# A change to a kernel

A Trainium2 kernel in raw Bass. Each change is traced through the code before it is run; then its result is given, and at the end why.

## The inputs

From the reference program:

~~~python
D_MODEL = 1024
BATCH = 1
SEQ = 512
DEPTH = 2
CHUNK = 64
N_MIXERS = 2
EPS = 1e-6
MLA_HEADS = 8
QK_NOPE = 128
QK_ROPE = 64
V_HEAD = 128
Q_LORA = 384
KV_LORA = 256
ROPE_THETA = 10000.0
Q_BLOCK = 128
SSM_WIDTH = D_MODEL
SSM_GROUP = 16
SSM_GROUPS = SSM_WIDTH // SSM_GROUP
SSM_STATE = 64
DT_MIN = 1e-3
DT_MAX = 1e-1
D_FF = 2816
CONV_W = 3
N_MLA_LAYERS = (DEPTH + 1) // 2
N_SSM_LAYERS = DEPTH // 2
kernel_name = "hybrid_mla_s5_convffn_stream_encoder"
~~~

The reference program's inputs, by name, type and shape:

~~~text
x: float32 [1, 512, 1024]
positions: int32 [1, 512]
mla_w_a: float32 [1, 1024, 704]
mla_g_q: float32 [1, 384]
mla_g_kv: float32 [1, 256]
mla_w_uq: float32 [1, 384, 1536]
mla_w_ukv: float32 [1, 256, 2048]
mla_w_o: float32 [1, 1024, 1024]
ssm_w_in: float32 [1, 1024, 1024]
ssm_lambda_re: float32 [1, 64, 64]
ssm_lambda_im: float32 [1, 64, 64]
ssm_log_dt: float32 [1, 64]
ssm_b_re: float32 [1, 64, 64, 16]
ssm_b_im: float32 [1, 64, 64, 16]
ssm_c_re: float32 [1, 64, 16, 64]
ssm_c_im: float32 [1, 64, 16, 64]
ssm_d: float32 [1, 1024]
ssm_w_glu: float32 [1, 1024, 2048]
ffn_w_up: float32 [2, 1024, 5632]
ffn_conv_w: float32 [2, 3, 5632]
ffn_conv_b: float32 [2, 5632]
ffn_w_down: float32 [2, 2816, 1024]
g_mix: float32 [2, 1024]
g_ffn: float32 [2, 1024]
g_final: float32 [1024]
~~~

## The kernel

This version passes the check below. Parts that the changes do not touch are left out, as marked.

~~~python
from contextlib import ExitStack
import numpy as np
import concourse.bass as bass
from concourse import mybir
P = 128
D, S, DEPTH = 1024, 512, 2
KD = D // P
TT = S // P
EPS = 1e-6
CHUNK = 64
HEADS, NOPE, ROPE, VH = 8, 128, 64, 128
Q_LORA, KV_LORA = 384, 256
# ... lines 13 to 18 left out
G, PS, C = 64, 64, 16
NQ = G // 2
LQ = S // 64
NK = S // LQ
NJ = KD
GJ = 2 * NQ // NJ
QJ = GJ // 2
# ... lines 26 to 41 left out
for _l in range(DEPTH):
    if _l == 1:
        PHASES += [("win", 8, 8), ("glu", 16, 8)]
    for _t, (_f0, _n) in enumerate(THIRDS):
# ... lines 46 to 59 left out
ROW_W = KD // 2
# ... lines 61 to 72 left out
UNIT_READ = {}
# ... lines 74 to 109 left out
NORMS = ["x", "kv", "q", "n_wo", "n_dn02", "n_glu", "n_dn12"]
# ... lines 111 to 118 left out
for _b in FFN0:
# ... lines 120 to 124 left out
    for _o in OPS_AT[_b]:
        if _o % MAT_OPS == MAT_OPS // 2 - 1:
            SPILL_AT[_b + 5] = ("O", _o // MAT_OPS)
# ... lines 128 to 137 left out
TURN_AT = {_b: _n for _n, _b in enumerate([FIRST[_p] + _c for _p in ("dn00", "dn01") for _c in range(1, 7)])}
assert len(TURN_AT) == 2 * len(TURN_PIECES) and all(any(_o % 3 == 0 for _o in OPS_AT[_b]) for _b in TURN_AT)
def build(nc, d):
    ctx = ExitStack()
    with ctx:
        base = [(nc.sbuf_base + 63) // 64 * 64]
        def place(name, shape, dt, at):
            size = 4 * int(np.prod(shape[1:]))
            assert at + size <= nc.sbuf_usable_end, (name, at + size - nc.sbuf_usable_end)
            t = nc.alloc_sbuf_tensor_at(name, list(shape), dt, offset=at)
            return t, (at + size + 31) // 32 * 32
# ... lines 149 to 151 left out
        def sem(name):
            return ctx.enter_context(nc.semaphore(name))
# ... lines 154 to 169 left out
        diag_at = base[0]
        DIAG = keep("DIAG", [P, TT, P])
        IDENT = keep("IDENT", [P, P])
# ... lines 173 to 185 left out
        MASK = keep("MASK", [P, C])
# ... lines 187 to 189 left out
        A0 = base[0]
        V, at = place("V", [P, TT, HEADS * VH], F32, g_at)
        QRS, at = place("QRS", [P, HEADS, S], FR, at)
        KH, at = place("KH", [P, HEADS, S], FR, A0)
        KL, at = place("KL", [P, HEADS, S], FR, at)
        q_at = at
        QH, at = place("QH", [P, HEADS, S], FR, at)
        ql_at = at
        QL, at = place("QL", [P, HEADS, S], FR, at)
        KR1, at = place("KR1", [P, S], FR, at)
        KR2 = [None, None]
        KR2[0], at = place("KR2E", [P, S], FR, at)
        KR2[1], at = place("KR2O", [P, S], FR, at)
        PR_ = [None] * TT
        PR_[TT - 1], attn_end = place("P3", [P, S], F32, at)
        FIRST_CHUNKS, _ = place("FIRST_CHUNKS", [P, S], F32, attn_end - 2048)
        PT = [None, None]
        PT[1], _ = place("PT1", [P, TT, S], F32, stat_at)
        CT = [None, None]
        for i in range(2):
            CT[i], _ = place(f"CT{i}", [P, S], F32, q_at + 2048 * (6 + i))
        FB, _ = place("FB", [P, S], F32, q_at + 2048 * 5)
        SSKV, _ = place("SSKV", [P, S], F32, q_at + 2048 * 4)
        RAWR = [place(f"RAWR{i}", [P, S], F32, ah_at + 2048 * (5 + i))[0] for i in range(3)]
        TMP, COS, SIN = (place(n, [P, S], F32, al_at + 2048 * (5 + i))[0] for i, n in enumerate(("TMP", "COS", "SIN")))
        SWAPPED = (TMP, SQ[0])
        POSI, at = place("POSI", [P, P], I32, ql_at)
        NSIN, at = place("NSIN", [P, P], F32, at)
        POSF, at = place("POSF", [P, P], F32, at)
        KANG, at = place("KANG", [P, P], F32, at)
        TRIG = [None, None]
# ... lines 221 to 227 stand in the diff
        Z, CV = [None, None], [None, None]
        for i in range(2):
            Z[i], at = place(f"Z{i}", [P, S + 2], F32, at)
            CV[i], at = place(f"CV{i}", [P, S], F32, at)
        SG, at = place("SG", [P, S], F32, at)
        HH, at = place("HH", [P, S], F32, at)
        WDH, end = place("WDH", [P, 2, NROW * S], FR, A0)
        WDL, end = place("WDL", [P, 2, NROW * S], FR, end)
        assert end <= f0
        TP, end = place("TP", [P, KD * TT, P], F32, at)
        XT, _ = place("XT", [P, KD * TT, P], F32, end)
        YT, end = place("YT", [P, TT, D], F32, g_at)
        OT, _ = place("OT", [P, TT, D], F32, end)
        GF, _ = place("GF", [P, D], F32, x_at)
        OO = [None, None]
        for i in (1, 0):
            OO[i], at = place(f"OO{i}", [P, 2, QJ, C, LQ], F32, at)
        TA, at = place("TA", [P, QJ, C, LQ], F32, at)
        TB, at = place("TB", [P, QJ, C, LQ], F32, at)
        at = max(at, attn_end)
        PWR, at = place("PWR", [P, NQ, LQ + 1], F32, at)
        PWI, at = place("PWI", [P, NQ, LQ + 1], F32, at)
        CRE, at = place("CRE", [P, NQ, C], F32, at)
        CIN, at = place("CIN", [P, NQ, C], F32, at)
        bbr_at = at
        BBR, at = place("BBR", [P, NQ, C], F32, at)
        BBI, at = place("BBI", [P, NQ, C], F32, at)
        BBK, at = place("BBK", [P, 2, QJ, 2 * C], F32, at)
        gm_at = at
        PT[0], _ = place("PT0", [P, TT, S], F32, gm_at)
        for i in range(TT - 1):
            PR_[i], _ = place(f"P{i}", [P, (i + 1) * P], F32, gm_at + 2048 * (i + 1))
        GM, at = place("GM", [P, 2, QJ, C, LQ], F32, at)
        BRE, _ = place("BRE", [P, NQ, C], F32, gm_at)
# ... lines 262 to 267 stand in the diff
        TM, O2 = [None] * NJ, [None] * NJ
        at = f0
        for i in range(2):
            TM[i], at = place(f"TM{i}", [P, 2 * QJ, C * LQ], F32, at)
            O2[i], at = place(f"O2{i}", [P, 2, QJ, C * LQ], F32, at)
        TM[3], O2[3] = TM[0], O2[0]
        for j in (5, 7):
            TM[j], _ = place(f"TM{j}", [P, 2 * QJ, C * LQ], F32, A0 + 4096 * (j - 5))
            O2[j], _ = place(f"O2{j}", [P, 2, QJ, C * LQ], F32, A0 + 4096 * (j - 4))
        for j in (2, 4, 6):
            TM[j], _ = place(f"TM{j}", [P, 2 * QJ, C * LQ], F32, ah_at + 2048 * j)
            O2[j], _ = place(f"O2{j}", [P, 2, QJ, C * LQ], F32, al_at + 2048 * j)
        for i in range(3):
            U2[i], at = place(f"U2{i}", [P, 2 * QJ, NK], F32, at)
        for i in range(2):
            XR[i], at = place(f"XR{i}", [P, QJ, NK + 1], F32, at)
            XI[i], at = place(f"XI{i}", [P, QJ, NK + 1], F32, at)
            UB[i], at = place(f"UB{i}", [P, LQ, NK], F32, at)
            Y2[i], at = place(f"Y2{i}", [P, 2 * QJ, NK], F32, at)
            YB[i], at = place(f"YB{i}", [P, LQ, NK], F32, at)
            RT[i], at = place(f"RT{i}", [P, QJ, NK], F32, at)
        SA, at = place("SA", [P, 2, QJ * NK], F32, at)
        SB, at = place("SB", [P, 2, QJ * NK], F32, at)
        SE, at = place("SE", [P, 2, QJ * NK], F32, at)
        VAL, _ = place("VAL", [P, S], F32, A0)
# ... lines 293 to 298 stand in the diff
        YD = nc.dram_tensor("yd_scratch", (NJ, P, LQ, NK), F32, kind="Internal").ap()
        s_raw = [sem(f"raw{i}_loaded") for i in range(RW)]
        s_hi, s_lo, s_mm, s_ev = sem("w_hi"), sem("w_lo"), sem("block_done"), sem("bank_read")
        s_rawh, s_hih, s_loh = [sem("raw0_half"), sem("raw1_half")], sem("w_hi_half"), sem("w_lo_half")
        s_thi, s_act = sem("tile_hi"), sem("tile_lo")
        s_sq, s_ss = sem("squared"), sem("sq_summed")
        s_st, s_std, s_dg, s_bc, s_rstd = sem("stat"), sem("std"), sem("diag"), sem("bcast"), sem("rstd")
        s_x = [sem(f"x{k}_loaded") for k in range(KD)]
        s_par, s_tab, s_pos, s_const = sem("gain_loaded"), sem("tables_loaded"), sem("pos_loaded"), sem("const_made")
        s_sml, s_ang, s_trig = sem("lambda_loaded"), sem("angles"), sem("trig")
        s_ra, s_cs, s_tdw, s_tdr = sem("rotary_angles"), sem("rotary_trig"), sem("trig_written"), sem("trig_spread")
        s_tv, s_fb, s_un, s_uh = sem("latent_squares"), sem("factor_copied"), sem("unit_done"), sem("unit_hi")
        s_read = {"kq": sem("kq_read"), "v": sem("v_read"), "r": sem("rope_read")}
        s_rq, s_rh, s_qr = sem("rope_turned"), sem("rope_hi"), sem("rope_halves")
        s_fc, s_mk, s_qx = sem("first_chunks_loaded"), sem("mask_rows"), [sem(f"QX{i}_copied") for i in range(4)]
        s_den, s_b, s_bb, s_neg = sem("ssm_den"), sem("B_loaded"), sem("B_made"), sem("C_negated")
        s_swp = [sem("even_halves_swapped"), sem("odd_halves_swapped")]
        s_sc, s_mx, s_p, s_pn, s_pt, s_ptc, s_pv = (sem(n) for n in (
# ... lines 317 to 323 stand in the diff
        s_rt, s_E, s_X, s_Y, s_g = sem("RT"), sem("E"), sem("states"), sem("Y"), sem("gelu")
        s_yw, s_yr = [sem("even_yd_written"), sem("odd_yd_written")], [sem("YB0_loaded"), sem("YB1_loaded")]
        s_sig = sem("sigmoid")
        s_tp, s_xt, s_gf, s_lr, s_lx = (sem(n) for n in (
            "x_blocks_turned", "x_rows_loaded", "gain_rows_loaded", "last_row_half", "last_x_half"))
        s_ra2, s_rb, s_rs, s_rc, s_wg = (sem(n) for n in ("row_sums", "row_bias", "row_std", "row_factor", "rows_weighted"))
        s_fin, s_of, s_out = sem("final"), sem("first_half_scaled"), sem("out_written")
        SPARE = {FIRST["glu"] + 3: KD - 2, FIRST["glu"] + 4: KD - 4}
        def rows_part(t, b):
            c = b - ROWS
            n = UNITS["dn12"] * P
            return t[:, c // ROW_W, n * (c % ROW_W):n * (c % ROW_W) + n]
        def w_hi(b):
            if b >= ROWS:
                return rows_part(WDH, b)
            if b in SPARE:
                return GH[:, SPARE[b]:SPARE[b] + 2, :].rearrange("p a s -> p (a s)")
            return WH[b % RH][:]
        def w_lo(b):
            if b >= ROWS:
                return rows_part(WDL, b)
            if b in SPARE:
                return GL[:, SPARE[b]:SPARE[b] + 2, :].rearrange("p a s -> p (a s)")
            return WL[b % RH][:]
        COLUMN_TILES = (slice(0, 64), slice(64, 128))
        ACC, BIAS = SM, MX
        LAST_ROWS = (BANK[NBLOCKS - 1], 6)
        WIDE, QUARTER = (slice(0, S), slice(S, D)), (slice(S, S + S // 2), slice(S + S // 2, D))
# ... lines 352 to 355 left out
        HALF_W = (slice(0, 4 * P), slice(4 * P, 8 * P))
        block = ctx.enter_context(nc.Block())
        def gain(kind, k):
            g0 = {"mix0": 0, "mix1": KD, "ffn0": 2 * KD, "ffn1": 3 * KD,
                  "q": 4 * KD, "kv": 4 * KD + KQ}[kind]
# ... lines 361 to 363 left out
        def cmaj(dram):
            return bass.AP(dram.tensor, dram.offset, [[NK, P], [C * LQ * NK, GJ], [1, NK]])
        @block.sync
        def _(sp):
# ... lines 368 to 394 left out
            for t, n in ((IDENT, "ident"), (CONV, "conv"), (DCOL, "dcol")):
# ... lines 396 to 402 left out
            def spill(j):
                sp.wait_ge(s_O, j + 1)
# ... lines 405 to 408 left out
            def tables():
                for n, t in enumerate((TRIG[0], TRIG[1], NSIN)):
# ... lines 411 to 430 left out
            def rope_copy(h):
                rows = slice(64 * (h % 2), 64 * (h % 2) + 64)
# ... lines 433 to 436 left out
                sp.dma_start(QX[h % 4][rows, :].bitcast(F32), QRS[rows, h, :].bitcast(F32)).then_inc(s_qx[h % 4], 16)
            ROPE_COPY_AT = {FIRST["wo"]: (1,), FIRST["wo"] + 1: (2, 3, 4, 5), FIRST["wo"] + 2: (6, 7)}
            for b in range(4, FIRST["win"] + 4):
# ... lines 440 to 450 left out
                if b in SPILL_AT:
                    what, j = SPILL_AT[b]
                    if what == "O":
# ... lines 454 to 461 left out
            def lags_in(j):
# ... lines 463 to 465 left out
                sp.dma_start(TM[j][:], bass.AP(k.tensor, k.offset, [[C * LQ, P], [C * LQ * P, GJ], [1, C * LQ]])
# ... lines 467 to 497 left out
        def _(act):
            act_ = nc.scalar.activation
            def hi(b):
# ... lines 501 to 512 left out
                act_(w_hi(b)[:, :n], RAW[b % RW][:, :n], ACT.Copy).then_inc(s_hi, 1)
# ... lines 514 to 533 left out
            def latent_hi(b, j):
                act.wait_ge(s_ev, WA_READ[b])
                act_(AH[:, b, :], CT[j][:], ACT.Copy).then_inc(s_thi, 1)
            def factor(norm, dst):
                act.wait_ge(s_bc, NORMS.index(norm) + 1)
                act_(dst[:], bank[3][:], ACT.Copy).then_inc(s_fb, 1)
            def hi_half(b, h):
                act.wait_ge((s_rawh if h == 0 else s_raw)[b], 16)
                act_(WH[b][:, HALF_W[h]], RAW[b][:, HALF_W[h]], ACT.Copy).then_inc(s_hih if h == 0 else s_hi, 1)
# ... lines 543 to 585 left out
            act_(NSIN[:], TRIG[1][:], ACT.Copy, scale=-1.0).then_inc(s_cs, 1)
            for n, t in enumerate((sm["cs"], sm["sn"])):
                act.wait_ge(s_ang, n + 2)
                act_(t[:], t[:], ACT.Sin).then_inc(s_trig, 1)
            def unit_hi(u):
                kind, i = unit_kind(u)
                act.wait_ge(s_un, u + 1)
                src = bank[UNIT_BANK[u]][:]
                if kind == "k":
                    act_(KH[:, i, :], src, ACT.Copy).then_inc(s_uh, 1)
                elif kind == "n":
                    act_(QH[:, i, :], src, ACT.Copy).then_inc(s_uh, 1)
                elif kind == "v":
                    b, t = i // TT, i % TT
                    act_(V[:, t, 512 * b:512 * b + 512], src, ACT.Copy).then_inc(s_read["v"], 1)
                else:
                    if i >= 2:
                        act.wait_ge(s_qr, i - 1)
                    act_(RAWR[(i + 1) % 3][:], src, ACT.Copy).then_inc(s_read["r"], 1)
            def key_rope_hi():
                act.wait_ge(s_rq, 1)
                act_(KR1[:], RAWR[0][:], ACT.Copy).then_inc(s_rh, 1)
            def rope_hi(r, parts=(0, 1)):
                act.wait_ge(s_rq, r + 2)
                t = RAWR[(r + 1) % 3]
                if 0 in parts:
                    act_(QRS[0:64, 2 * r, :], t[0:64, :], ACT.Copy)
                if 1 in parts:
                    act_(QRS[64:128, 2 * r + 1, :], t[64:128, :], ACT.Copy).then_inc(s_rh, 1)
# ... lines 615 to 640 left out
            act_(CIN[:], CIN[:], ACT.Copy, scale=-1.0).then_inc(s_neg, 1)
# ... lines 642 to 656 left out
            def pt_copy(n):
# ... lines 658 to 661 left out
                act_(PT[h % 2][:, 0:qb + 1, qb * P:(qb + 1) * P],
                     bank[5 + n % 3][:, 0:(qb + 1) * P].rearrange("p (a b) -> p a b", a=qb + 1),
                     ACT.Copy).then_inc(s_ptc, 1)
            def o_hi(h):
                act.wait_ge(s_pv, h + 1)
                act_(AH[:, h, :], bank[h % 2][:], ACT.Copy).then_inc(s_thi, 1)
            def hi_part(b, h):
                act.wait_ge(s_raw[b % RW], 16 * (b // RW + 1))
                act.wait_ge(s_un, UNIT_END[b - RH])
                m = act_(WH[b % RH][:, HALF_W[h]], RAW[b % RW][:, HALF_W[h]], ACT.Copy)
# ... lines 672 to 694 left out
                if n == 4 * HEADS + 1:
                    o_hi(HEADS - 2)
            o_hi(HEADS - 1)
            act.wait_ge(s_tab, 16 * 3)
            def next_tile(key, kind, j, b):
                act.wait_ge(s_ev, nth(b))
                act_(GH[:, j, :], X[:, j, :], ACT.Identity, scale=gain(kind, j)).then_inc(s_thi, 1)
                square(X[:, j, :], SQ[j % 2], key, j)
            for j, b in enumerate(span("wo")):
                act.wait_ge(s_mm, nth(b))
                if j < KD - 1:
                    hi(b + RH)
                next_tile("n_wo", "ffn0", j, b)
            hi(FIRST["up00"] + RH - 1)
            def block_rows(j):
                if j >= 1:
                    act.wait_ge(s_et, j)
                for r, t in enumerate((BBR, BBI)):
                    for gi in range(2):
                        rows = slice(64 * gi, 64 * gi + 64)
                        m = act_(BBK[rows, r, :, C * gi:C * gi + C], t[rows, QJ * j:QJ * j + QJ, :], ACT.Copy)
# ... lines 716 to 723 stand in the diff
                     ACT.Copy).then_inc(s_etc, 1)
            def lags_out(j):
                act.wait_ge(s_etc, j + 1)
                act.wait_ge(s_k0, j + 2)
                if j >= 1:
                    act.wait_ge(s_kw, 16 * j)
                strip = KP[:]
                lags = bass.AP(strip.tensor, LQ - 1, [[C * (2 * LQ - 1), P], [-1, LQ], [2 * LQ - 1, C], [1, LQ]])
                act_(KT[:].rearrange("p t (c s) -> p t c s", s=LQ), lags, ACT.Copy).then_inc(s_kt, 1)
            def matrices_of(b):
                if b in MAT_AT:
                    matrices_out(MAT_AT[b])
                    if MAT_AT[b] + 1 < NJ:
                        block_rows(MAT_AT[b] + 1)
                if b - 1 in MAT_AT:
                    lags_out(MAT_AT[b - 1])
            def ffn(l, done):
                std(done[0])
                if l == 0:
                    act.wait_ge(s_bb, 1)
                    act.wait_ge(s_k0, 1)
                    block_rows(0)
                for t, (f0_, n) in enumerate(THIRDS):
# ... lines 747 to 750 left out
                    def hid(i):
                        act.wait_ge(s_h, h0 + i + 1)
                        act_(AH[:, i, :], HH[:], ACT.Copy).then_inc(s_thi, 1)
# ... lines 754 to 780 left out
                    for j, b in enumerate(span(f"dn{l}{t}")):
# ... lines 782 to 801 left out
            def decay(j):
# ... lines 803 to 806 left out
                act_(RT[j % 2][:, :, 1:], small["r8"][:, QJ * j:QJ * j + QJ].unsqueeze(2).broadcast_to(
                    [P, QJ, NK - 1]), ACT.Copy).then_inc(s_rt, 1)
            def gelu(j):
# ... lines 810 to 812 left out
                for gi in range(2):
                    m = act_(Y2[j % 2][:, gi::2, :], bank[4 + 2 * (j % 2) + gi][:, 0:QJ * NK].rearrange(
                        "p (a k) -> p a k", k=NK), ACT.Gelu_apprx_tanh)
# ... lines 816 to 822 left out
            def u_in(j):
# ... lines 824 to 826 left out
                nc.scalar.dma_start(U2[j % 3][:], cmaj(UD[j])).then_inc(s_ur[j % 3], 16)
# ... lines 828 to 832 left out
            def y_tile(j):
                act.wait_ge(s_yr[j % 2], 16 * (j // 2 + 1))
                act_(AH[:, j, :], YB[j % 2][:].rearrange("p s k -> p (s k)"), ACT.Copy).then_inc(s_thi, 1)
# ... lines 836 to 898 left out
        def _(dve):
# ... lines 900 to 907 left out
            def add_square(key, j, ss=None, first=False):
# ... lines 909 to 913 left out
                else:
                    dve.wait_ge(s_ss, n)
                    v.tensor_tensor(ss[:], ss[:], SQ[j % 2][:], ALU.add).then_inc(s_ss, 1)
            def rstd_cols(norm, col):
# ... lines 918 to 924 left out
                for t in range(TT):
                    m = v.tensor_scalar(DIAG[:, t, :], IDENT[:], col[:, t:t + 1], None, ALU.mult)
# ... lines 927 to 939 left out
            def rotary_angles(dst, cosine):
                v.tensor_scalar(KANG[:], POSF[:], 1.0 / TWO_PI, 0.25 if cosine else 0.0, ALU.mult, ALU.add)
                v.drain()
                v.tensor_scalar(KANG[:], KANG[:], MAGIC, MAGIC, ALU.add, ALU.subtract)
                v.drain()
                src = POSF
                for part in (PI_1, PI_2, PI_3):
                    v.scalar_tensor_tensor(out=dst[:], in0=KANG[:], scalar=-part, in1=src[:], op0=ALU.mult, op1=ALU.add)
                    v.drain()
                    src = dst
                if cosine:
                    v.tensor_scalar(dst[:], dst[:], np.pi / 2, None, ALU.add)
# ... lines 952 to 988 left out
            def mean_square(norm):
                c0 = TT * NORMS.index(norm)
                dve.wait_ge(s_st, NORMS.index(norm) + 1)
                v.tensor_tensor(MSQ[:], bank[2][:, c0:c0 + TT], RX[:], ALU.mult)
# ... lines 993 to 995 left out
            v.tensor_tensor(SSKV[:], SQ[0][:], SQ[1][:], ALU.add).then_inc(s_ss, 2)
# ... lines 997 to 1018 left out
            v.tensor_tensor(SS[:], SS[:], SQ[0][:], ALU.add).then_inc(s_ss, 1)
# ... lines 1020 to 1025 left out
            def unit_lo(u):
                kind, i = unit_kind(u)
                hi_, lo_ = (KH, KL) if kind == "k" else (QH, QL)
# ... lines 1029 to 1031 left out
            def turned(k, parts=(0, 1, 2)):
# ... lines 1033 to 1038 left out
                if 2 in parts:
                    v.drain()
                    v.tensor_tensor(RAWR[k % 3][:], RAWR[k % 3][:], t[:], ALU.add).then_inc(s_rq, 1)
            def key_rope_lo():
                dve.wait_ge(s_rh, 1)
                for i, rows in enumerate((slice(0, 64), slice(64, 128))):
                    m = v.tensor_tensor(KR2[i][rows, :], RAWR[0][rows, :], KR1[rows, :].bitcast(F32), ALU.subtract)
                m.then_inc(s_qr, 1)
            def rope_lo(r, parts=(0, 1)):
                t = RAWR[(r + 1) % 3]
                dve.wait_ge(s_rh, r + 2)
                for i in parts:
                    rows, other = (slice(0, 64), slice(64, 128)) if i == 0 else (slice(64, 128), slice(0, 64))
                    m = v.tensor_tensor(QRS[other, 2 * r + i, :], t[rows, :], QRS[rows, 2 * r + i, :].bitcast(F32),
# ... lines 1053 to 1132 left out
                    lo_part(FIRST["wo"], n - 14)
                if n in (18, 19):
                    rope_lo(3, (n - 18,))
                if n in (21, 22):
                    lo_part(FIRST["wo"] + 1, n - 21)
                if n in (25, 26):
                    lo_part(FIRST["wo"] + 2, n - 25)
                if n >= 12 and n % 4 == 0:
                    o_lo((n - 12) // 4)
            o_lo(HEADS - 2)
            o_lo(HEADS - 1)
            for p in range(2):
                v.memset(Z[p][:, 0:2], 0.0)
            v.memset(KP[:], 0.0)
            v.memset(BBK[:], 0.0)
            v.drain().then_inc(s_k0, 1)
            def next_tile(key, kind, j, first=False):
                dve.wait_ge(s_thi, TILE0[key] + j + 1)
                v.scalar_tensor_tensor(out=GL[:, j, :], in0=X[:, j, :], scalar=gain(kind, j),
                                       in1=GH[:, j, :].bitcast(F32), op0=ALU.mult,
                                       op1=ALU.subtract).then_inc(s_act, 1)
# ... lines 1154 to 1159 stand in the diff
                qs = slice(QJ * j, QJ * j + QJ)
                if o < 6:
                    pr, pi = (t[:, qs, 1:LQ + 1] for t in (PWR, PWI))
                    cr, ci = CRE, CIN
                else:
                    pr, pi = (t[:, qs, LQ - 1::-1] for t in (PWR, PWI))
                    cr, ci = BBR, BBI
                pr, pi = (x.unsqueeze(2).broadcast_to(sh) for x in (pr, pi))
                cr, ci = (x[:, qs, :].unsqueeze(3).broadcast_to(sh) for x in (cr, ci))
                if i == 0:
                    dve.wait_ge(s_pw, 1)
# ... lines 1171 to 1176 stand in the diff
                    v.tensor_tensor(TB[:], pi, ci, ALU.mult)
                elif o == 2:
                    v.drain()
                    if j >= 2:
                        dve.wait_ge(s_et, j - 1)
                        dve.wait_ge(s_ow, 16 * (j - 1))
                    v.tensor_tensor(OO[j % 2][:, 0], TA[:], TB[:], ALU.add)
                elif o == 3:
                    v.tensor_tensor(TA[:], pr, ci, ALU.mult)
                elif o == 4:
                    v.tensor_tensor(TB[:], pi, cr, ALU.mult)
                elif o == 5:
                    v.drain()
                    v.tensor_tensor(OO[j % 2][:, 1], TA[:], TB[:], ALU.subtract).then_inc(s_O, 1)
                elif o == 6:
                    v.tensor_tensor(TA[:], pr, cr, ALU.mult)
                elif o == 7:
# ... lines 1194 to 1201 stand in the diff
                elif o == 10:
# ... lines 1203 to 1209 stand in the diff
                ta, tb = (t[:].rearrange("p q c s -> p (q c s)").rearrange("p (n c) -> p n c", c=C) for t in (TA, TB))
                dve.wait_ge(s_b, 16 * 2)
                v.drain()
                v.tensor_tensor(ta, cr, BRE[:] if real else BIM[:], ALU.mult)
                v.tensor_tensor(tb, ci, BIM[:] if real else BRE[:], ALU.mult)
                v.drain()
                m = v.tensor_tensor((BBR if real else BBI)[:], ta, tb, ALU.subtract if real else ALU.add)
                if not real:
                    m.then_inc(s_bb, 1)
            def turn_op(i):
                c, o = divmod(i, 2)
                n, q0, nq = TURN_PIECES[c]
                sl, ks = slice(q0, q0 + nq), slice(1, n)
                ta, tb = (t[:].rearrange("p q c s -> p (q c s)")[:, 0:nq * (n - 1)].rearrange("p (q k) -> p q k", k=n - 1)
                          for t in (TA, TB))
                wr, wi = (t[:, sl, n:n + 1].broadcast_to([P, nq, n - 1]) for t in (WC, WS))
                if i == 0:
                    dve.wait_ge(s_wk, 1)
                v.drain()
                v.tensor_tensor(ta, (WC if o == 0 else WS)[:, sl, ks], wr, ALU.mult)
                v.tensor_tensor(tb, (WS if o == 0 else WC)[:, sl, ks], wi, ALU.mult)
                v.drain()
                m = v.tensor_tensor((WC if o == 0 else WS)[:, sl, n + 1:2 * n], ta, tb, ALU.subtract if o == 0 else ALU.add)
                if i == 2 * len(TURN_PIECES) - 1:
                    m.then_inc(s_wcs, 1)
            def lag0(j):
                dve.wait_ge(s_et, j + 1)
                if j >= 1:
                    dve.wait_ge(s_kt, j)
                v.scalar_tensor_tensor(out=KP[:, :, LQ - 1], in0=MASK[:], scalar=DCOL[:, j:j + 1],
                                       in1=bank[2][:, 0:C], op0=ALU.mult, op1=ALU.add).then_inc(s_k0, 1)
# ... lines 1241 to 1249 left out
            for j, b in enumerate(span("wo")):
# ... lines 1251 to 1257 left out
            def ffn(l, done):
                rstd(done[0], RSTD, RCOL)
                for t, (f0_, n) in enumerate(THIRDS):
# ... lines 1261 to 1268 left out
                    for i in range(n):
                        for p in range(2):
# ... lines 1271 to 1275 left out
                            rows = (l, t) == (1, 2)
                            more = rows_blocks(2 * i + p) if rows else ()
                            if rows and b + RH >= ROWS:
# ... lines 1279 to 1285 left out
                            v.scalar_tensor_tensor(out=CV[p][:], in0=Z[p][:, 1:S + 1], scalar=CONV[:, c, 1:2],
                                                   in1=CV[p][:], op0=ALU.mult, op1=ALU.add)
                            v.drain()
                            m = v.scalar_tensor_tensor(out=CV[p][:], in0=Z[p][:, 0:S], scalar=CONV[:, c, 0:1],
                                                       in1=CV[p][:], op0=ALU.mult, op1=ALU.add)
# ... lines 1291 to 1296 left out
                            if last and not rows:
# ... lines 1298 to 1305 left out
                    for j, b in enumerate(span(f"dn{l}{t}")):
# ... lines 1307 to 1319 left out
            def row_add(w, t):
# ... lines 1321 to 1324 left out
                v.tensor_tensor(YT[:, t, WIDE[w]].rearrange("p (j f) -> p j f", f=P),
                                bank[BANK[b]][:].rearrange("p (j f) -> p j f", f=P), x_rows(w, t), ALU.add).then_inc(s_ev, 1)
            def last_add(h):
                dve.wait_ge(s_lr, h + 1)
                v.tensor_tensor(YT[:, TT - 1, QUARTER[h]].rearrange("p (j f) -> p j f", f=P),
                                bank[LAST_ROWS[h]][:, h * S // 2:(h + 1) * S // 2].rearrange("p (j f) -> p j f", f=P),
                                x_rows(1, TT - 1)[:, 2 * h:2 * h + 2, :], ALU.add).then_inc(s_lx, 1)
# ... lines 1332 to 1354 left out
            def states(j):
                p = j % 2
                n = QJ * NK
                sh = [P, 2, n]
                wc, ws = (t[:, QJ * j:QJ * j + QJ, :].rearrange("p q k -> p (q k)").unsqueeze(1).broadcast_to(sh)
# ... lines 1360 to 1370 left out
                v.tensor_tensor(SE[:, 0], SA[:, 0], SB[:, 1], ALU.add)
# ... lines 1372 to 1374 left out
                for r in range(2):
                    v.tensor_tensor_scan(SA[:, r], rt, SE[:, r], 0.0, ALU.mult, ALU.add)
# ... lines 1377 to 1382 left out
                v.tensor_tensor(XR[p][:, :, 1:], SE[:, 0].rearrange(q, k=NK), SB[:, 1].rearrange(q, k=NK), ALU.subtract)
                v.tensor_tensor(XI[p][:, :, 1:], SB[:, 0].rearrange(q, k=NK), SE[:, 1].rearrange(q, k=NK),
                                ALU.add).then_inc(s_X, 1)
# ... lines 1386 to 1406 left out
            for i in range(KD):
# ... lines 1408 to 1418 left out
                v.tensor_tensor(x, VAL[:].rearrange("p (s k) -> p s k", s=LQ), x, ALU.add).then_inc(s_ev, 1)
# ... lines 1420 to 1433 left out
            for t in range(TT - 2):
                row_factor(t)
                v.drain()
                row_scale(t, slice(0, D)).then_inc(s_fin, 1)
# ... lines 1438 to 1452 left out
        def _(pool):
# ... lines 1454 to 1456 left out
            def cmul(o_r, o_i, ar, ai, br, bi, t1, t2):
# ... lines 1458 to 1465 left out
                m = tt(o_i, t1, t2, ALU.add)
# ... lines 1467 to 1469 left out
            def reduce_angle(dst, ang, k, t, cosine):
                g.tensor_scalar(k, ang, 1.0 / TWO_PI, 0.25 if cosine else 0.0, ALU.mult, ALU.add)
                g.drain()
                g.tensor_scalar(k, k, MAGIC, MAGIC, ALU.add, ALU.subtract)
                g.drain()
                src = ang
                for part in (PI_1, PI_2, PI_3):
                    g.tensor_scalar(t, k, -part, None, ALU.mult)
                    g.drain()
                    tt(dst, src, t, ALU.add)
                    g.drain()
                    src = dst
                if cosine:
                    g.tensor_scalar(dst, dst, np.pi / 2, None, ALU.add)
# ... lines 1484 to 1496 left out
            tt(f["t3"], f["t1"], f["t2"], ALU.add).then_inc(s_ang, 1)
# ... lines 1498 to 1502 left out
            g.tensor_scalar(f["r"], f["ar"], -1.0, None, ALU.add)
# ... lines 1504 to 1507 left out
            tt(f["t1"], f["t1"], f["t2"], ALU.add)
# ... lines 1509 to 1529 left out
            def mask_rows(i):
                rows = slice(64 - 64 * i, 128 - 64 * i)
                g.memset(KR2[i][rows, 0:CHUNK].bitcast(F32), 0.0)
                return g.tensor_scalar(KR2[i][rows, CHUNK:], (QX[2][:].bitcast(F32) if i == 0 else FIRST_CHUNKS)[rows, 0:S - CHUNK],
                                       NEG, None, ALU.mult)
            mask_rows(1)
            for i in (1, 0):
                rows = slice(64 - 64 * i, 128 - 64 * i)
                for t in (QX[i], QX[i + 2]):
                    m = g.tensor_copy(t[rows, :], FIRST_CHUNKS[rows, :])
                m.then_inc(s_mk, 1)
                g.drain()
            g.memset(PWR[:, :, 0], 1.0)
            g.memset(PWI[:, :, 0], 0.0)
            g.drain()
            for k in range(LQ):
                m = cmul(PWR[:, :, k + 1], PWI[:, :, k + 1], PWR[:, :, k], PWI[:, :, k], f["ar"], f["ai"],
                         f["t1"], f["t2"])
            m.then_inc(s_pw, 1)
            pool.wait_ge(s_sc, 4)
            mask_rows(0).then_inc(s_mk, 1)
            g.drain()
            pool.wait_ge(s_pv, HEADS)
            g.memset(WC[:, :, 0:1], 1.0)
            g.memset(WS[:, :, 0:1], 0.0)
            g.tensor_copy(WC[:, :, 1], f["wr"])
            g.tensor_copy(WS[:, :, 1], f["wi"])
            g.drain()
            n = 1
            while 2 * n < NK:
                a, c = (t[:, :, n] for t in (WC, WS))
# ... lines 1561 to 1566 stand in the diff
            pool.wait_ge(s_et, NJ)
            pool.wait_ge(s_act, TILE0["h02"] + THIRDS[2][1])
            for j in (0, 1, 6):
                fetch(j)
            pool.wait_ge(s_mm, nth(FIRST["win"] - 1))
            fetch(2)
            pool.wait_ge(s_ur[1], 16)
            fetch(4)
            pool.wait_ge(s_Y, 1)
            fetch(3)
            for j in (5, 7):
                pool.wait_ge(s_E, j - 3)
                fetch(j)
        @block.tensor
        def _(pe):
            mm = nc.tensor.matmul
            def unit(b, u, hi_, lo_, k, start, stop, out=None):
                out = bank[BANK[b]][:] if out is None else out
                wh, wl = w_hi(b)[:, u * P:(u + 1) * P], w_lo(b)[:, u * P:(u + 1) * P]
                mm(out, wh, hi_[:, k, :], start=start, stop=False)
                mm(out, wh, lo_[:, k, :], start=False, stop=False)
                return mm(out, wl, hi_[:, k, :], start=False, stop=stop)
# ... lines 1589 to 1592 left out
            def stats(norm, ss=None):
                ss = ss or SS
                c0 = {"kv": TT, "q": 2 * TT}.get(norm, 0)
                pe.wait_ge(s_ss, SQ_END[norm])
                for t in range(TT):
                    for r0 in range(0, P, 32):
                        m = mm(bank[2][r0:r0 + 32, c0 + t:c0 + t + 1], ss[:, t * P + r0:t * P + r0 + 32], ONES[:, 0:1],
                               start=True, stop=True)
                m.then_inc(s_st, 1)
            def spread_column(out, t):
                return mm(out[:, t * P:(t + 1) * P], RCOL[:, t:t + 1].broadcast_to([P, P]), IDENT[:], start=True, stop=True)
            def bcast(norm):
# ... lines 1605 to 1610 left out
                mm(bank[3][:], ONES[:], DIAG[:].rearrange("p a b -> p (a b)"), start=True, stop=True).then_inc(s_bc, 1)
# ... lines 1612 to 1648 left out
            for _ in range(4):
                mm(bank[3][:], ONES[:], WARM[:], start=True, stop=True)
# ... lines 1651 to 1681 left out
            def unit_free(u):
                before = [w for w in range(u) if UNIT_BANK[w] == UNIT_BANK[u]]
                if before:
                    kind, n = UNIT_READ[before[-1]]
                    pe.wait_ge(s_read[kind], n)
# ... lines 1687 to 1690 left out
            def project(u):
                kind, i = unit_kind(u)
                out = bank[UNIT_BANK[u]][:]
                unit_free(u)
                if kind == "k":
# ... lines 1696 to 1701 left out
                elif kind == "v":
                    b, t = FIRST["ukv"] + 2 * (i // TT) + 1, i % TT
                    pe.wait_ge(s_lo, b + 1)
                    ts = slice(t * P, (t + 1) * P)
                    for k in range(KKV):
                        wh, wl = (w[b % RH][:, 512 * k:512 * k + 512] for w in (WH, WL))
                        mm(out, AH[:, k, ts], wh, start=(k == 0), stop=False)
                        mm(out, AH[:, k, ts], wl, start=False, stop=False)
                        m = mm(out, AL[:, k, ts], wh, start=False, stop=(k == KKV - 1))
# ... lines 1711 to 1730 left out
            def scores(n):
# ... lines 1732 to 1746 left out
                qs = slice(qb * P, (qb + 1) * P)
                out = bank[2 + n % 3][:, :N]
                mm(out, QH[:, h, qs], KH[:, h, :N], start=True, stop=False)
                mm(out, QH[:, h, qs], KL[:, h, :N], start=False, stop=False)
                mm(out, QL[:, h, qs], KH[:, h, :N], start=False, stop=False)
                mm(out, QRS[:, h, qs], KR1[:, :N], start=False, stop=False)
                mm(out, (QX[h % 4] if h >= 1 else QRS[:, 0])[:, qs], KR2[h % 2][:, :N], start=False, stop=True).then_inc(s_sc, 1)
            def turn(n):
# ... lines 1755 to 1760 left out
                for kb in range(qb + 1):
                    m = nc.tensor.transpose(bank[5 + n % 3][:, kb * P:(kb + 1) * P],
                                            PR_[qb][:, kb * P:(kb + 1) * P], IDENT[:])
                m.then_inc(s_pt, 1)
            def pv(h, kbs):
# ... lines 1766 to 1774 left out
                for kb in kbs:
                    m = mm(bank[h % 2][:, kb * P:], V[:, kb, h * VH:(h + 1) * VH], PT[h % 2][:, kb, kb * P:],
# ... lines 1777 to 1794 left out
                    m.then_inc(s_mm, 1)
            turn(4 * HEADS - 3)
            pv(HEADS - 2, range(TT))
            pe.wait_ge(s_lo, WO + 1)
            pe.wait_ge(s_p, 4 * HEADS - 2)
            heads(0, range(0, 6))
            turn(4 * HEADS - 2)
            turn(4 * HEADS - 1)
            pe.wait_ge(s_lo, WO + 2)
            pe.wait_ge(s_ptc, 4 * HEADS - 2)
            heads(1, range(0, 6))
            pv(HEADS - 1, range(TT))
            heads(0, (6,))
            heads(1, (6,))
            pe.wait_ge(s_lo, WO + 3)
            heads(2, range(0, 3))
            heads(0, (7,))
            heads(2, range(3, 7))
            heads(1, (7,))
            heads(2, (7,))
            for b in span("wo")[3:]:
                whole(b, KD, AH, AL)
# ... lines 1817 to 1823 stand in the diff
                for r in range(2):
                    for q in range(QJ):
                        mm(bank[6][32 * q:32 * q + 32, 0:P], BBK[:, r, q, :], OO[j % 2][:, r, q].rearrange("p c s -> p (c s)"),
# ... lines 1827 to 1838 stand in the diff
                    up, dn = f"up{l}{t}", f"dn{l}{t}"
                    first_pair(up, tile0, KD, GH, GL, norm=norm if t == 0 else None, ahead=3 if t == 0 else 0)
                    for b in span(up)[3 if t == 0 else 2:]:
                        if b in MAT_AT:
                            matrices(MAT_AT[b])
                        whole(b, KD, GH, GL)
                    if dn == "dn12":
                        continue
                    first_pair(dn, TILE0[f"h{l}{t}"], n, AH, AL, ahead=n // 2 if n == KD else n - 1)
                    for b in span(dn)[2:]:
                        if b in MAT_AT:
                            matrices(MAT_AT[b])
                        whole(b, n, AH, AL)
            def row_group(w, t, ks, part=None):
                b = ROWS + ROW_W * w + t
                n, c0 = (S, 0) if part is None else (S // 2, part * S // 2)
                out = bank[BANK[b] if part is None else LAST_ROWS[part]][:, c0:c0 + n]
                tok = slice(t * P, (t + 1) * P)
                if 0 in ks and part != 1 and bank_free(b) > 0:
                    pe.wait_ge(s_ev, bank_free(b))
                for k in ks:
                    if t == 0:
                        pe.wait_ge(s_lo, ROWS + ROW_W * w + (S * (k + 1) - 1) // (NROW * P) + 1)
                    if w == 0 and t == 0:
                        pe.wait_ge(s_act, TILE0["h12"] + k + 1)
                    cols = slice(S * k + c0, S * k + c0 + n)
                    mm(out, AH[:, k, tok], WDH[:, w, cols], start=(k == 0), stop=False)
                    mm(out, AL[:, k, tok], WDH[:, w, cols], start=False, stop=False)
                    m = mm(out, AH[:, k, tok], WDL[:, w, cols], start=False, stop=(k == NROW - 1))
                if NROW - 1 in ks:
                    m.then_inc(s_mm if part is None else s_lr, 1)
            ffn(0, "n_wo", TILE0["n_wo"])
# ... lines 1871 to 1886 stand in the diff
                pe.wait_ge(s_tmr[j], 16)
                if j == 1:
                    pe.wait_ge(s_ev, nth(FIRST["win"] + 2))
                if j >= 2:
                    pe.wait_ge(s_g, j - 1)
                for gi in range(2):
                    for q in range(QJ):
                        for rows in COLUMN_TILES:
                            mm(bank[4 + 2 * p + gi][rows, q * NK:(q + 1) * NK], TM[j][:, 2 * q + gi, rows],
                               U2[j % 3][:, 2 * q + gi, :], start=(q == 0), stop=False, skip_group_check=True)
            def outputs_of_states(j):
                p = j % 2
                pe.wait_ge(s_X, j + 1)
                pe.wait_ge(s_or[j], 16)
                for r, x in enumerate((XR, XI)):
                    for q in range(QJ):
                        for out in COLUMN_TILES:
                            for gi in range(2):
                                rows = slice(64 * gi, 64 * gi + 64)
                                m = mm(bank[4 + 2 * p + gi][out, q * NK:(q + 1) * NK], O2[j][rows, r, q, out],
                                       x[p][rows, q, 0:NK], start=False, stop=(r == 1), skip_group_check=True)
# ... lines 1908 to 1961 left out
def kernel(**inp):
# ... lines 1963 to 1993 left out
    uq = np.concatenate([uq[:, 2 * i:2 * i + 2, NOPE:].reshape(Q_LORA, 2 * ROPE) if kind == "r" else uq[:, i, :NOPE]
                         for kind, i in QUNITS], 1)
# ... lines 1996 to 2004 left out
    for l in range(DEPTH):
        up = a["ffn_w_up"][l].reshape(D, 2, NF, P).transpose(0, 2, 1, 3)
        for t, (f0, n) in enumerate(THIRDS):
            put(f"w_up{l}{t}", blocks(up[:, f0:f0 + n].reshape(D, 2 * n * P)))
            down = a["ffn_w_down"][l][f0 * P:(f0 + n) * P]
            if f"dn{l}{t}" == "dn12":
                rows = down.reshape(n, P, 2, S).transpose(2, 1, 0, 3).reshape(2, P, ROW_W, n * P)
                put("w_dn12", rows.transpose(0, 2, 1, 3).reshape(KD, P, n * P))
# ... lines 2013 to 2016 left out
    put("ld", halves(np.broadcast_to(a["ssm_log_dt"][0][:, None], (G, PS))))
# ... lines 2018 to 2022 left out
    put("mask", np.tile(np.eye(C, dtype=np.float32), (P // C, 1)))
    nc = bacc.Bacc("TRN2", target_bir_lowering=False, num_devices=1, dynamic_dma_scratch_size=1024)
    d = {}
    for name, x in arrays.items():
        d[name] = nc.dram_tensor("in_" + name, x.shape, mybir.dt.from_np(x.dtype), kind="ExternalInput").ap()
    d["out"] = nc.dram_tensor("out", (S, D), F32, kind="ExternalOutput").ap()
# ... lines 2029 to 2031 left out
~~~

## The check

Each version is built for the chip and then run in the instruction-level simulator with its race detector on. The run must end, and the outputs must be finite and agree with the reference within bounds. A version can fail by a data race, a semaphore race, a deadlock, NaN or inf, wrong values, a read of memory that it has not written, or a refusal by the build. The simulator fills memory that was never written with NaN and refuses most reads of bytes that still belong to an earlier tile.

## Change 1, to the kernel above

~~~diff
--- before.py
+++ after.py
@@ -221,7 +221,7 @@
         TRIG[0], at = place("COSQ", [P, P], F32, at)
         TRIG[1], at = place("SINQ", [P, P], F32, at)
         WARM, _ = place("WARM", [P, S], F32, at)
-        ET, at = place("ET", [P, NJ, 2, QJ, P], F32, A0)
+        ET, at = place("ET", [P, NJ * 2, 4, QJ, 32], F32, A0)
         WC, at = place("WC", [P, NQ, NK], F32, at)
         WS, at = place("WS", [P, NQ, NK], F32, at)
         f0 = at
@@ -262,6 +262,7 @@
         BIM, _ = place("BIM", [P, NQ, C], F32, gm_at + 2048)
         KP, at = place("KP", [P, C, 2 * LQ - 1], F32, at)
         KT, at = place("KT", [P, LQ, C * LQ], F32, at)
+        GT = [place(f"GT{i}", [P, 4, QJ, 32], F32, a)[0] for i, a in enumerate((diag_at, at))]
         QX = [place(f"QX{i}", [P, S], FR, a)[0] for i, a in enumerate((bbr_at, bbr_at + 2048, at, diag_at))]
         U2, XR, XI, UB, Y2, YB, RT = ([None, None] for _ in range(7))
         U2 = [None] * 3
@@ -293,6 +294,7 @@
         SIG, _ = place("SIG", [P, S], F32, A0 + 2048)
         bank = [ctx.enter_context(nc.psum_tensor(f"bank{i}", [P, S], F32)) for i in range(8)]
         OD = nc.dram_tensor("od_scratch", (NJ, P, 2, QJ * C * LQ), F32, kind="Internal").ap()
+        GD = nc.dram_tensor("gd_scratch", (P, NJ * 2, 4, QJ * 32), F32, kind="Internal").ap()
         KD_ = nc.dram_tensor("kd_scratch", (NJ, P, LQ, C * LQ), F32, kind="Internal").ap()
         UD = nc.dram_tensor("ud_scratch", (NJ, P, LQ, NK), F32, kind="Internal").ap()
         TD = nc.dram_tensor("td_scratch", (3, P, P), F32, kind="Internal").ap()
@@ -317,7 +319,8 @@
             "scores", "row_max", "exps", "probs", "probs_t", "probs_t_copied", "pv"))
         s_c, s_cv, s_sg, s_h = (sem(n) for n in ("tap2", "conv", "gate", "hidden"))
         s_spar, s_pw, s_wk, s_wcs = sem("s5_loaded"), sem("powers"), sem("turn_powers"), sem("turns")
-        s_O, s_G, s_bbk, s_et, s_etc = sem("O"), sem("G"), sem("BBK"), sem("ET"), sem("ET_copied")
+        s_O, s_bbk, s_et, s_etc = sem("O"), sem("BBK"), sem("lag_sums"), sem("lags_copied")
+        s_gt, s_gw, s_etl = sem("G_blocks_turned"), sem("gd_written"), sem("ET_loaded")
         s_kp, s_k0, s_kt, s_kw, s_ow = sem("KP"), sem("K0"), sem("KT"), sem("kd_written"), sem("od_written")
         s_tmr, s_or = [sem(f"TM{j}_loaded") for j in range(NJ)], [sem(f"O{j}_loaded") for j in range(NJ)]
         s_uw, s_ur = sem("ud_written"), [sem(f"U{i}_loaded") for i in range(3)]
@@ -716,8 +719,6 @@
                 m.then_inc(s_bbk, 1)
             def matrices_out(j):
                 act.wait_ge(s_et, j + 1)
-                for r in range(2):
-                    act_(ET[:, j, r, :, :], bank[4 + r][:].rearrange("p (q m) -> p q m", q=QJ), ACT.Copy)
                 if j >= 1:
                     act.wait_ge(s_kt, j)
                 act_(KP[:, :, LQ:], bank[6][:, 0:P].rearrange("p (c s) -> p c s", s=LQ)[:, :, 0:LQ - 1],
@@ -1154,6 +1155,11 @@
                 add_square(key, j, first=first)
             def add_x(b, j):
                 v.tensor_tensor(X[:, j, :], bank[BANK[b]][:], X[:, j, :], ALU.add).then_inc(s_ev, 1)
+            def turn_blocks(j, r):
+                if j >= 1:
+                    dve.wait_ge(s_gw, 64 * (2 * j + r - 1))
+                v.transpose(GT[r][:].rearrange("p b q f -> p q b f"),
+                            GM[:, r].rearrange("p q c s -> p q (c s)").rearrange("p q (b f) -> p q b f", f=32)).then_inc(s_gt, 1)
             def matrix_op(i):
                 j, o = divmod(i, MAT_OPS)
                 sh = [P, QJ, C, LQ]
@@ -1171,6 +1177,10 @@
                     dve.wait_ge(s_neg, 1)
                 if o % 3 == 0:
                     v.drain()
+                if o == 9:
+                    turn_blocks(j, 0)
+                if o == 0 and j >= 1:
+                    turn_blocks(j - 1, 1)
                 if o == 0:
                     v.tensor_tensor(TA[:], pr, cr, ALU.mult)
                 elif o == 1:
@@ -1194,8 +1204,6 @@
                     v.tensor_tensor(TB[:], pi, ci, ALU.mult)
                 elif o == 8:
                     v.drain()
-                    if j >= 1:
-                        dve.wait_ge(s_et, j)
                     v.tensor_tensor(GM[:, 0], TA[:], TB[:], ALU.subtract)
                 elif o == 9:
                     v.tensor_tensor(TA[:], pr, ci, ALU.mult)
@@ -1203,7 +1211,10 @@
                     v.tensor_tensor(TB[:], pi, cr, ALU.mult)
                 else:
                     v.drain()
-                    v.tensor_tensor(GM[:, 1], TA[:], TB[:], ALU.add).then_inc(s_G, 1)
+                    v.tensor_tensor(GM[:, 1], TA[:], TB[:], ALU.add)
+                    if j == NJ - 1:
+                        v.drain()
+                        turn_blocks(j, 1)
             def input_matrix(real):
                 sh = [P, NQ, C]
                 cr, ci = (small[n][:].unsqueeze(2).broadcast_to(sh) for n in ("cr", "ci"))
@@ -1561,6 +1572,15 @@
                 m = cmul(WC[:, :, 2 * n], WS[:, :, 2 * n], a, c, a, c, f["t1"], f["t2"])
                 n *= 2
             m.then_inc(s_wk, 1)
+            for j in range(NJ):
+                for r in range(2):
+                    pool.wait_ge(s_gt, 2 * j + r + 1)
+                    for a in range(4):
+                        out = GD[:, 2 * j + r, a, :].rearrange("(b i) x -> i b x", b=4)
+                        g.dma_start(out, GT[r][32 * a:32 * a + 32].rearrange("i b q f -> i b (q f)")).then_inc(s_gw, 16)
+                pool.wait_ge(s_gw, 128 * (j + 1))
+                g.dma_start(ET[:, 2 * j:2 * j + 2].rearrange("p r a q f -> p r a (q f)"), GD[:, 2 * j:2 * j + 2]
+                            ).then_inc(s_etl, 16)
             def fetch(j):
                 g.dma_start(O2[j][:], OD[j].rearrange("p r (q n) -> p r q n", q=QJ)).then_inc(s_or[j], 16)
             pool.wait_ge(s_ow, 16 * NJ)
@@ -1817,7 +1837,6 @@
             def matrices(j):
                 pe.wait_ge(s_bbk, j + 1)
                 pe.wait_ge(s_O, j + 1)
-                pe.wait_ge(s_G, j + 1)
                 if j >= 1:
                     pe.wait_ge(s_etc, j)
                     pe.wait_ge(s_k0, j + 1)
@@ -1827,12 +1846,8 @@
                            start=(r == 0), stop=(r == 1), skip_group_check=True)
                 for r, t in enumerate((CRE, CIN)):
                     for q in range(QJ):
-                        mm(bank[2][32 * q:32 * q + 32, 0:C], BBK[:, r, q, :], t[:, QJ * j + q, :],
+                        m = mm(bank[2][32 * q:32 * q + 32, 0:C], BBK[:, r, q, :], t[:, QJ * j + q, :],
                            start=(r == 0), stop=(r == 1), skip_group_check=True)
-                for r in range(2):
-                    for q in range(QJ):
-                        m = nc.tensor.transpose(bank[4 + r][:, q * P:(q + 1) * P],
-                                                GM[:, r, q].rearrange("p c s -> p (c s)"), IDENT[:])
                 m.then_inc(s_et, 1)
             def ffn(l, norm, tile0):
                 for t, (f0_, n) in enumerate(THIRDS):
@@ -1871,16 +1886,15 @@
             def inputs(j):
                 pe.wait_ge(s_ur[j % 3], 16 * (j // 3 + 1))
                 if j == 0:
-                    pe.wait_ge(s_etc, NJ)
+                    pe.wait_ge(s_etl, 16 * NJ)
                 if j >= 2:
                     pe.wait_ge(s_X, j - 1)
                 for q in range(QJ):
                     for r in range(2):
-                        for gi in range(2):
-                            rows = slice(64 * gi, 64 * gi + 64)
+                        for a in range(4):
                             c0 = (QJ * r + q) * NK
-                            m = mm(bank[2 + j % 2][rows, c0:c0 + NK], ET[:, j, r, q, rows], U2[j % 3][:, 2 * q + gi, :],
-                                   start=True, stop=True)
+                            m = mm(bank[2 + j % 2][32 * a:32 * a + 32, c0:c0 + NK], ET[:, 2 * j + r, a, q, :],
+                                   U2[j % 3][:, 2 * q + a // 2, :], start=True, stop=True, skip_group_check=True)
                 m.then_inc(s_E, 1)
             def outputs_of_inputs(j):
                 p = j % 2
~~~

### Trace

1. Hunks in order.
 - ET is reshaped to [P, 16, 4, QJ, 32].
 - GT[0] is placed at diag_at and GT[1] at the address after KT.
 - DRAM scratch GD is added.
 - s_G goes; s_gt, s_gw and s_etl come.
 - ACT `matrices_out` loses its copies from banks 4 and 5 into ET.
 - DVE gains `turn_blocks`, called at o == 9, at o == 0 of the next j, and at the end for j = 7.
 - The s_et wait before GM[:, 0] goes, and so does the s_G increment.
 - Pool gains a loop of 8 × (2 × 4 writes to GD, then one load of ET).
 - PE `matrices` loses its s_G wait and its transposes.
 - PE `inputs` waits on s_etl and runs four 32-row matmuls per (q, r).

2. Sizes: NQ = 32, NJ = 8, GJ = 8, QJ = 4, LQ = 8, NK = 64. ET was 8·2·4·128·4 = 32768 bytes and is now 16·4·4·32·4 = 32768 bytes, so WC, WS and f0 do not move. GT is 4·4·32·4 = 2048 bytes, exactly the size of DIAG and of QX[2], which already sits at the GT[1] address. Space is not exceeded.

3. Is the index algebra right? A 32×32 block transpose gives GT[32a+i, b, q, f] = GM[32a+f, q, 32b+i]. The DMA writes row 32b+i, slot a of GD, from `GT[r][32 * a:32 * a + 32]`. So ET[p, 2j+r, a, q, f] = GM[32a+f, q, p], the same matrix the PE transpose gave. Output rows 32a to 32a+31 use `U2[..][:, 2 * q + a // 2, :]`; a = 0, 1 are group 0 and a = 2, 3 group 1, matching the old `rows` for gi. The values agree.

4. Are the operands legal? The DVE transpose is in 32×32 blocks, SBUF to SBUF, which the Trainium skill's page on VectorE allows. The GD writes are [32, 4, 128] on both sides, with partitions in the leading dim. The 32-row outputs start at 0, 32, 64, 96, as the bank 6 matmuls already do. Each (quadrant, column range) of inputs is a single matmul with start=True, so nothing is accumulated across a cleared bit.

5. GM on DVE: GM[:, 0] is written at o = 8. At o = 9, `if o % 3 == 0: v.drain()` runs before turn_blocks(j, 0). GM[:, 1] is written at o = 11 and the drain at o = 0 of j+1 precedes turn_blocks(j, 1). For j = 7 the added `v.drain()` does it. GM's only reader is now DVE itself, so the removed s_et wait has no PE read left to protect; later drains separate the transposes from the rewrites.

6. Removed waits on PE: s_G covered only the transposes. The last `m` is now a bank 2 matmul, still later than the bank 6 ones, so s_et still covers banks 2 and 6. In `inputs`, s_etl ≥ 128 covers all eight ET loads, since that is the full total.

7. ET against later tenants: TM[5] and O2[5] occupy A0 to A0+8192, that is, ET of j = 0 and 1. `pool.wait_ge(s_E, j - 3)` gives 2 before fetch(5) and 4 before fetch(7). That closes the O2 writes; the TM loads' waits are in left-out lines.

8. GT[1] against SE: from A0, KT ends near 94464, and SE starts near 94336, so they overlap. DVE `states` needs the inputs' result; inputs(0) waits s_etl, and Pool issued the last ET load only after `pool.wait_ge(s_gw, 128 * (j + 1))` = 1024. The GT[1] reads are over by then, provided the left-out lines of `states` wait on s_E.

9. Its wait and the choice between `spread_column` and DIAG are in left-out lines, so whether n_dn02 rewrites DIAG while the DMA of (7, 0) is still reading stays open.

10. Now the reuse of GT. Number the pieces n = 2j + r. Each has four DMAs of 16 on s_gw, so 64 per piece. DVE waits `s_gw, 64 * (2 * j + r - 1)`, which for (1, 0) is 64: piece 0 must be written out before GT[0] is overwritten. Which increments exist by then?
 - DVE: turn (0,0) at o = 9 of j = 0, s_gt = 1. Turn (0,1) at o = 0 of j = 1 has no wait (j = 0), s_gt = 2. Turn (1,0) at o = 9 of j = 1 waits s_gw ≥ 64.
 - Pool: waits s_gt ≥ 1, issues four DMAs from GT[0]; waits s_gt ≥ 2, issues four from GT[1]; only then waits s_gw ≥ 128.
 Between the two groups of four nothing waits on s_gw. So when DVE tests 64, up to 128 increments can be in flight.

11. Can the 64 be made of a mixture? The Trainium skill's page on DMA says that for a DMA issued from GpSimd each of the 16 engines posts its own +1, that nothing orders DMAs across engines, and that two DMAs in flight on one semaphore let a wait pass before the earlier has landed. For example, 56 increments of piece 0 and 8 of piece 1 meet the wait while one DMA of piece 0 still reads GT[0]. Sharing the Pool queue does not order completions.

12. Is it closed elsewhere for (1, 0)? Between o = 0 and o = 9 DVE's visible waits are s_et, s_ow and the s_b family, none fed by s_gw; PE's `matrices` does not wait on s_gw or s_etl either. No printed line closes it.

13. Other trips. Turn (1,1) waits 128: Pool issues pieces 2 and 3 only after s_gw ≥ 128, so that threshold is exact. Turn (4,0) waits 448: pieces 0 to 5 give 384 exactly, but pieces 6 and 7 share the next 128, so the same mixture is possible. Turn (7,0) waits 832 over pieces 12 and 13. The fault recurs at every (j, 0) for j ≥ 1; every (j, 1) is sound.

14. Deadlock? Pool's loop needs only s_gt and its own DMAs; DVE needs s_gw from pieces already turned. s_wk is incremented before the loop. No cycle shows.

15. Weighing: values, shapes and GM ordering hold up. The strongest fault is the shared s_gw: a threshold in the middle of two unordered groups of increments, first at j = 1. Its consequence would be an overwrite of GT[0] under a DMA read, but the wait itself is ambiguous and would be met first. The DIAG overlap ranks second and rests on unseen lines. The forecast is a semaphore race, with a data race as the alternative naming.

Verdict before the run: it fails with a semaphore race (chance of passing: 17 in 100).

### Result

The version failed with a semaphore race.

~~~text
SemaphoreRace: DVE (I-3390) waits for semaphore $180 gd_written >= 64, which can be met by Pool (I-5234) (incremented it to 16), Pool (I-5235) (incremented it to 32), Pool (I-5236) (incremented it to 48), Pool (I-5237) (incremented it to 64) and also by Pool (I-5239) (incremented it to 80), Pool (I-5240) (incremented it to 96), Pool (I-5241) (incremented it to 112), Pool (I-5242) (incremented it to 128): on hardware the wait may pass after either.
~~~

## Trying a fix

Steps 10 and 11 found it. The wait of DVE (I-3390) for `gd_written` >= 64 is the one of `turn_blocks(1, 0)`; Pool (I-5234) to (I-5237) write out GT[0], and (I-5239) to (I-5242) write out GT[1] on the same semaphore.

~~~diff
--- before.py
+++ after.py
@@ -321,5 +321,6 @@
         s_spar, s_pw, s_wk, s_wcs = sem("s5_loaded"), sem("powers"), sem("turn_powers"), sem("turns")
         s_O, s_bbk, s_et, s_etc = sem("O"), sem("BBK"), sem("lag_sums"), sem("lags_copied")
-        s_gt, s_gw, s_etl = sem("G_blocks_turned"), sem("gd_written"), sem("ET_loaded")
+        s_gt, s_etl = sem("G_blocks_turned"), sem("ET_loaded")
+        s_gw = [sem("GT0_written"), sem("GT1_written")]
         s_kp, s_k0, s_kt, s_kw, s_ow = sem("KP"), sem("K0"), sem("KT"), sem("kd_written"), sem("od_written")
         s_tmr, s_or = [sem(f"TM{j}_loaded") for j in range(NJ)], [sem(f"O{j}_loaded") for j in range(NJ)]
@@ -924,4 +925,6 @@
                                            op0=ALU.mult, op1=ALU.mult)
                     v.drain()
+                if norm == "n_dn02":
+                    dve.wait_ge(s_gw[0], 64 * NJ)
                 for t in range(TT):
                     m = v.tensor_scalar(DIAG[:, t, :], IDENT[:], col[:, t:t + 1], None, ALU.mult)
@@ -1158,5 +1161,5 @@
             def turn_blocks(j, r):
                 if j >= 1:
-                    dve.wait_ge(s_gw, 64 * (2 * j + r - 1))
+                    dve.wait_ge(s_gw[r], 64 * j)
                 v.transpose(GT[r][:].rearrange("p b q f -> p q b f"),
                             GM[:, r].rearrange("p q c s -> p q (c s)").rearrange("p q (b f) -> p q b f", f=32)).then_inc(s_gt, 1)
@@ -1578,6 +1581,7 @@
                     for a in range(4):
                         out = GD[:, 2 * j + r, a, :].rearrange("(b i) x -> i b x", b=4)
-                        g.dma_start(out, GT[r][32 * a:32 * a + 32].rearrange("i b q f -> i b (q f)")).then_inc(s_gw, 16)
-                pool.wait_ge(s_gw, 128 * (j + 1))
+                        g.dma_start(out, GT[r][32 * a:32 * a + 32].rearrange("i b q f -> i b (q f)")).then_inc(s_gw[r], 16)
+                for r in range(2):
+                    pool.wait_ge(s_gw[r], 64 * (j + 1))
                 g.dma_start(ET[:, 2 * j:2 * j + 2].rearrange("p r a q f -> p r a (q f)"), GD[:, 2 * j:2 * j + 2]
                             ).then_inc(s_etl, 16)
~~~

Each GT buffer gets its own semaphore. Before `turn_blocks(j, r)` only j groups of 64 can exist on s_gw[r], because the next group needs the s_gt increment that follows the wait. Pool's two waits take full totals. If `rstd_cols` runs for n_dn02, the added wait before DIAG covers the read of piece (7, 0); it would deadlock only if that norm came before the last turn, which is unlikely. Left-out waits on the reused addresses, and one more semaphore, remain the risk. Chance of passing: 77 in 100.

The patched version passed the check.

The run confirms that with one semaphore per GT buffer the race is gone; the patched version was not run on a chip. The two lists of waits cure the fault and leave Pool's two groups of four free to overlap. The wait before DIAG for n_dn02 is not needed for this fault. It rests on a guess at left-out lines, as step 9 did.

## Why change 1 failed

The message reports that the writes of GT[1] can meet the wait meant for those of GT[0]. The rule behind it is on the Trainium skill's page on DMA: a DMA issued from GpSimd posts sixteen separate +1s, nothing orders DMAs across engines, and with two DMAs in flight on one semaphore the later one's increments can fill the count.

Before the change no DMA read these blocks: PE transposed GM into PSUM, and the `s_et` wait before `GM[:, 0]` guarded the rewrite.

A chip can be harmed: DVE could overwrite GT[0] while a DMA still reads it (not run).

The trace in hindsight. The thresholds 64, 128, 448 and 832 recount correctly, as do the sizes and the two offsets behind the SE overlap: SE starts at 94336 from A0 and is 2048 bytes long, and GT[1] starts at 94464, where KT ends, so they share 94464 to 96384.

Step 12 is false in "s_ow and the s_b family": the `s_ow` wait printed in `matrix_op` stands under `if j >= 2`, so it does not run for j = 1, and the printed `s_b` wait is in `input_matrix`, not in `matrix_op`. Its conclusion survives.

Steps 8 and 9 rested on left-out lines. The patched version keeps GT[1] over SE with no wait added there, so step 8's overlap is not a fault under the check. It also keeps GT[0] on DIAG, and no fault was reported there. The pass bears out steps 3, 4 and 14 in the simulator.

To carry over. When a change puts DMAs from two alternating buffers on one semaphore, list every DMA whose increments can arrive at each wait. A threshold below their combined total shows which buffer has been read out only if every increment left uncounted is ordered after the wait or after the increments that it counts, as at every (j, 1) here. Otherwise give each buffer its own semaphore, or wait for the full total.
